# A change to a kernel

A Trainium2 kernel in Tile for eight cores. Each change is traced through the code before it is run; then its result is given, and at the end why.

## The inputs

From the reference program:

~~~python
D_MODEL = 1024
BATCH = 1
SEQ = 512
DEPTH = 1
CTX_LEN = 256
GRID_W = 64
EPS = 1e-6
DN_HEADS = 8
DN_DK = 128
DN_DV = 128
DN_QK = DN_HEADS * DN_DK
DN_V = DN_HEADS * DN_DV
DN_CONV = 3
DN_CHUNK = 64
ATTN_HEADS = 8
ATTN_KV_HEADS = 2
ATTN_GROUP = ATTN_HEADS // ATTN_KV_HEADS
ATTN_DH = 128
ATTN_Q = ATTN_HEADS * ATTN_DH
ATTN_KV = ATTN_KV_HEADS * ATTN_DH
Q_BLOCK = 128
ROPE_THETA = 10000.0
ROPE_FREQS = ATTN_DH // 4
FFN_HIDDEN = 2816
FFN_RES_WEIGHT = 0.5
N_MOD = 9
IN_SIZES = (2 * DN_QK + DN_V, DN_V, 4 * DN_HEADS, ATTN_Q, 2 * ATTN_KV, 2 * D_MODEL)
IN_W = 2 * DN_QK + DN_V + DN_V + 4 * DN_HEADS + ATTN_Q + 2 * ATTN_KV + 2 * D_MODEL
kernel_name = 'hybrid_deltanet_gqa_macaron_prefix_block'
_drawn_inputs = setup_float32
def setup_float32(seed: int = 0) -> dict:
    key = jax.random.key(0)
    ks = jax.random.split(key, 28)
    f32 = jnp.float32
    def nrm(i, shape, std):
        return std * jax.random.normal(ks[i], shape, f32)
    def gain(i, shape):
        return 1.0 + 0.1 * jax.random.normal(ks[i], shape, f32)
    dt = jnp.exp(jax.random.uniform(ks[15], (DEPTH, 2, DN_HEADS), f32, math.log(1e-3), math.log(1e-1)))
    return {
        'x': nrm(0, (BATCH, SEQ, D_MODEL), 1.0),
        'c': nrm(1, (BATCH, D_MODEL), 1.0),
        'ctx': nrm(2, (BATCH, CTX_LEN, D_MODEL), 1.0),
        'c_ctx': nrm(3, (D_MODEL,), 1.0),
        'w_mod': nrm(4, (DEPTH, D_MODEL, N_MOD * D_MODEL), 0.5 * D_MODEL ** -0.5),
        'b_mod': nrm(5, (DEPTH, N_MOD * D_MODEL), 0.01),
        'ffn1_pre': gain(6, (DEPTH, D_MODEL)),
        'ffn1_post': gain(7, (DEPTH, D_MODEL)),
        'ffn1_w_gu': nrm(8, (DEPTH, D_MODEL, 2 * FFN_HIDDEN), D_MODEL ** -0.5),
        'ffn1_w_down': nrm(9, (DEPTH, FFN_HIDDEN, D_MODEL), FFN_HIDDEN ** -0.5),
        'mix_pre': gain(10, (DEPTH, D_MODEL)),
        'mix_post': gain(11, (DEPTH, D_MODEL)),
        'w_in': nrm(12, (DEPTH, D_MODEL, IN_W), D_MODEL ** -0.5),
        'dn_conv': nrm(13, (DEPTH, DN_CONV, 2 * DN_QK + DN_V), DN_CONV ** -0.5),
        'dn_a_log': jnp.log(jax.random.uniform(ks[14], (DEPTH, 2, DN_HEADS), f32, 1.0, 16.0)),
        'dn_dt_bias': dt + jnp.log(-jnp.expm1(-dt)),
        'dn_out_norm': gain(16, (DEPTH, DN_DV)),
        'w_dn_out': nrm(17, (DEPTH, DN_V, D_MODEL), DN_V ** -0.5),
        'attn_q_norm': gain(18, (DEPTH, ATTN_DH)),
        'attn_k_norm': gain(19, (DEPTH, ATTN_DH)),
        'w_attn_out': nrm(20, (DEPTH, ATTN_Q, D_MODEL), ATTN_Q ** -0.5),
        'w_out': nrm(21, (DEPTH, D_MODEL, D_MODEL), D_MODEL ** -0.5),
        'ffn2_pre': gain(22, (DEPTH, D_MODEL)),
        'ffn2_post': gain(23, (DEPTH, D_MODEL)),
        'ffn2_w_gu': nrm(24, (DEPTH, D_MODEL, 2 * FFN_HIDDEN), D_MODEL ** -0.5),
        'ffn2_w_down': nrm(25, (DEPTH, FFN_HIDDEN, D_MODEL), FFN_HIDDEN ** -0.5),
    }
def setup_float32(seed=0):
    import zlib
    import numpy as np
    out = dict(_drawn_inputs(seed))
    spreads = {}
    factors = {'b_mod': 3.823,
     'ffn1_post': 3.426,
     'attn_q_norm': 8.0,
     'attn_k_norm': 8.0,
     'ffn2_pre': 2.87,
     'ffn2_post': 3.91,
     'dn_out_norm': 3.493}
    for name, (base, spread) in spreads.items():
        noise = np.random.default_rng([zlib.crc32(name.encode()), seed]).standard_normal(out[name].shape)
        drawn = base * np.exp(spread * noise) if base else spread * noise
        out[name] = jnp.asarray(drawn.astype(out[name].dtype))
    for name, factor in factors.items():
        out[name] = (out[name] * factor).astype(out[name].dtype)
    return out
def setup_inputs():
    return {k: jnp.asarray(v).astype(jnp.bfloat16) for k, v in setup_float32(0).items()}
~~~

## The kernel

This version passes the check below. Parts that the changes do not touch are left out, as marked.

~~~python
import math
import numpy as np
import ml_dtypes
import concourse.bass as bass
from concourse import mybir
AF = mybir.ActivationFunctionType
ALU = mybir.AluOpType
AX = mybir.AxisListType
BF = mybir.dt.bfloat16
F32 = mybir.dt.float32
G8 = [list(range(8))]
EPS = 1e-6
# ... lines 13 to 15 left out
GR = [("c", 32, 256, 0, 1), ("x", 48, 384, 32, 0), ("y", 16, 128, 80, 0)]
def input_shard_spec():
    return {}
def _tables():
# ... lines 20 to 29 left out
    for lv in range(7):
        s = 1 << lv
# ... lines 32 to 40 left out
    c1 = np.concatenate([ident, sel], 1)
# ... lines 42 to 48 left out
    return c1.astype(ml_dtypes.bfloat16), c2.astype(ml_dtypes.bfloat16), cs
def kernel(tc, ins, outs):
    nc = tc.nc
    V, A, T, PL, SP = nc.vector, nc.scalar, nc.tensor, nc.gpsimd, nc.sync
    pid = nc.partition_id()
    out = outs[0]
    c1n, c2n, csn = _tables()
    c1d = nc.inline_tensor(c1n, name="cst1")
# ... lines 57 to 59 left out
    def dep(a, b):
        tc.add_manual_dep(a.ins, b.ins.name, SYNC, reason="order")
    from contextlib import ExitStack
    es = ExitStack()
    with es:
        sb = es.enter_context(tc.sbuf_pool(name="sb", bufs=1))
# ... lines 66 to 72 stand in the diff
        def wt(shape, dt, name, bufs=2):
            return wk.tile(shape, dt, name=name, tag=name, bufs=bufs)
        c1 = st([128, 144], BF, "c1")
        c2 = st([128, 5 * 128 + 14 * 128], BF, "c2")
        cs = st([128, 2, 512], F32, "cs")
        ident = c1[:, 0:128]
        sel = c1[:, 128:144]
# ... lines 80 to 82 left out
        LM = c2[:, 640:640 + 14 * 128].rearrange("p (l d i) -> p l d i", l=7, d=2)
        early = st([128, 2816], BF, "early")
        xo = early[0:96, 0:1024]
        er = st([26, 128], BF, "er")
        fr = st([59, 128], BF, "fr")
# ... lines 88 to 90 left out
        def kv(t, k, n, o=0):
            return t[:, o:o + k * n].rearrange("p (k n) -> p k n", k=k)
        wm = kv(W1, 8, 1152)
        wat = kv(W1, 8, 1024)
        wgu2, wd2 = kv(W1, 8, 704), kv(W1, 3, 1024, 5632)
        wgu1, wd1 = kv(W2, 8, 704), kv(W2, 3, 1024, 5632)
        wdn = kv(W2, 8, 1024)
        win = W3[:].rearrange("p (k a n) -> p k a n", k=8, a=9)
        wou = kv(W3, 8, 1024)
        wba32 = st([128, 8, 32], BF, "wba32")
# ... lines 101 to 116 stand in the diff
            if len(loads) >= 3:
                dep(d, loads[-3])
            loads.append(d)
            return d
        def ld_gu(w, src):
            s = src[0].rearrange("(k p) n -> p k n", p=128)
            for kk in range(0, 8, 4):
                ld(w[:, kk:kk + 4, 0:HS], s[:, kk:kk + 4, bass.ds(pid * HS, HS)])
                ld(w[:, kk:kk + 4, HS:2 * HS], s[:, kk:kk + 4, bass.ds(pid * HS + HID, HS)])
        def ld_d(w, src):
            s = src[0]
            ld(w[:, 0:2, :], s[bass.ds(pid * HS, 256), :].rearrange("(h p) n -> p h n", p=128))
            ld(w[0:96, 2, :], s[bass.ds(pid * HS + 256, 96), :])
        ld_gu(wgu1, ins["ffn1_w_gu"])
        ld_d(wd1, ins["ffn1_w_down"])
        for k0 in range(0, 8, 2):
            ld(wm[:, k0:k0 + 2, 256:1152], wmd[:, k0:k0 + 2, bass.ds(pid * 896 + 2048, 896)])
        r0 = 0
# ... lines 135 to 141 stand in the diff
        for nm in ("ffn1_post", "mix_pre", "mix_post", "ffn2_pre", "ffn2_post"):
            ldrow(nm, 8, ins[nm][0].rearrange("(k p) -> k p", p=128))
        for q in range(3):
            ldrow("cv%d" % q, 3, ins["dn_conv"][0, :, bass.ds(pid * 128 + q * 1024, 128)])
        for nm in ("dn_out_norm", "attn_q_norm", "attn_k_norm"):
            ldrow(nm, 1, ins[nm][0:1, :])
        ld(c2[:], c2d[:, :])
        wi = ins["w_in"][0].rearrange("(k p) n -> p k n", p=128)
        kvh = pid // 4
        cols = {"q": pid * 128, "k": pid * 128 + 1024, "v": pid * 128 + 2048, "z": pid * 128 + 3072,
                "qa": pid * 128 + 4128, "ka": kvh * 128 + 5152, "va": kvh * 128 + 5408}
        WI = {"k": 0, "v": 1, "ka": 2, "va": 3, "q": 4, "z": 5, "qa": 6, "g0": 7, "g1": 8}
        for nm in ("k", "v"):
# ... lines 155 to 162 stand in the diff
        ld(win[:, 4:8, 7:9, :].rearrange("p k a n -> p k (a n)"), wi[:, 4:8, bass.ds(pid * 256 + 5664, 256)])
        ld(cs[:].rearrange("p a t -> p (a t)"), csd[:, :])
        def ld_out(w, nm):
            s = ins[nm][0].rearrange("(r p) n -> p r n", p=128)
# ... lines 167 to 169 left out
        V.tensor_copy(out=idf[:], in_=ident[0:4, 0:4])
# ... lines 171 to 176 left out
        onesd = st([128, 128], BF, "onesd")
        V.memset(onesd[:], 1.0 / 128)
        onesk = st([128, 128], BF, "onesk")
        V.memset(onesk[:], 128.0)
        epsc = st([128, 1], F32, "epsc")
        V.memset(epsc[:], EPS)
        epsq = st([128, 1], F32, "epsq")
        V.memset(epsq[:], EPS * 128)
        epsl = epsc
        A.preload_act_table_set("natural_log_exp_and_others")
        agx = [st([128, 8, 8, g[1]], BF, "agx" + g[0]) for g in GR]
# ... lines 188 to 191 left out
        rc1 = st([128, 8, 3, 64], BF, "rc1")
        rc2 = st([128, 8, 64], BF, "rc2")
        R2 = st([128, 6144], BF, "R2")
        agh2 = R2[:, 0:4096].rearrange("p (R c t) -> p R c t", R=8, c=8)
        h0s = [kv(R2, 8, g[2], o) for g, o in zip(GR, (0, 2048, 5120))]
        rcw = [rcv[j][:] for j in range(4)]
        fin = [rcv[4][:], rcv[5][:], R2[:, 4096:5120], R2[:, 5120:6144]]
        shared = [t[:] for t in (*agx, md0, md1, *rcv, rc1, rc2, R2)]
        cc = es.enter_context(tc.collective(replica_groups=G8, shared_outs=shared, sems=25))
        semi = [0]
        def xchg(dst, src, **how):
            s = cc.sems[semi[0]]
            semi[0] += 1
            inc = cc.remote_dma_broadcast_einops(dst, src, remote_sem=s, **how)
            cc.wait_inc(s, inc, acquire=[dst])
        pe = bank("B", BF)
        T.transpose(pe[:, 0:26], er[:], ident[0:26, 0:26])
        eT = st([128, 26], F32, "eT")
        V.tensor_copy(out=eT[:], in_=pe[:, 0:26])
        sg = st([128, 16], F32, "sg")
        A.activation(out=sg[:], in_=eT[:, 0:16], func=AF.Exp, scale=-1.0)
        A.activation(out=sg[:], in_=sg[:], func=AF.Ln, bias=1.0)
        A.activation(out=sg[:], in_=sg[:], func=AF.Exp, scale=-1.0)
        csT = st([128, 2, 8], BF, "csT")
        V.tensor_tensor(out=csT[:].rearrange("p v k -> p (v k)"), in0=sg[:], in1=eT[:, 0:16], op=ALU.mult)
        pm = bank("B")
# ... lines 218 to 221 left out
        V.tensor_tensor(out=m0[:], in0=pm[:, 0:4].rearrange("p (b v) -> p b v", b=2),
                        in1=eT[:, 16:18].unsqueeze(2).broadcast_to([128, 2, 2]), op=ALU.add)
        xT = st([128, 8, 96], BF, "xT")
        px = bank("B", BF)
# ... lines 226 to 228 left out
        V.tensor_copy(out=xT[:], in_=pxv)
        sqx = kv(early, 8, 96, 1024)
        A.activation(out=sqx, in_=pxv, func=AF.Square)
        def rstd(sq, n, ones, eps, nm, K=8):
            p = bank("B")
            for k in range(K):
                T.matmul(p[:, 0:n], lhsT=ones[:], rhs=sq[k], start=(k == 0), stop=(k == K - 1))
            r = wt([128, 512], F32, "rst")
            A.activation(out=r[:, 0:n], in_=p[:, 0:n], func=AF.Ln, bias=eps[:])
            A.activation(out=r[:, 0:n], in_=r[:, 0:n], func=AF.Exp, scale=-0.5)
            return r
        r = rstd([sqx[:, c, :] for c in range(8)], 96, onesm, epsc, "r0")
        for gi, (gn, n, N, o0, mv) in enumerate(GR):
            xh = kv(early, 8, n, 1792 + o0 * 8)
            V.tensor_tensor(out=xh, in0=xT[:, :, o0:o0 + n], in1=r[:, o0:o0 + n].unsqueeze(1).broadcast_to([128, 8, n]), op=ALU.mult)
            xchg(agx[gi][:], xh, repeat="R p c t -> S p R c t")
            if gi == 0:
                xchg(md0[:], m0[:], repeat="R p b v -> S p R b v")
        md0v = md0[:].rearrange("p R b v -> p (R b) v")
        sc1 = st([128, 8, 2], F32, "sc1")
        V.tensor_scalar_add(out=sc1[:], in0=md0v[:, 8:16, :], scalar1=1.0)
# ... lines 250 to 257 stand in the diff
                    T.matmul(pb[0:hs, 0:N], lhsT=w[:, k, HS + h0:HS + h0 + hs], rhs=rhs(k), start=(k == 0), stop=(k == 7))
                e = wt([128, 512], F32, "f32t", 4)
                A.activation(out=e[0:hs, 0:N], in_=pa[0:hs, 0:N], func=AF.Exp, scale=-1.0)
                A.activation(out=e[0:hs, 0:N], in_=e[0:hs, 0:N], func=AF.Ln, bias=1.0)
                A.activation(out=e[0:hs, 0:N], in_=e[0:hs, 0:N], func=AF.Exp, scale=-1.0)
# ... lines 263 to 271 stand in the diff
                    V.tensor_copy(out=y[:, 0:512], in_=p[:])
                else:
                    A.copy(out=y[:, 512:1024], in_=p[:])
            xchg(dst, y[:], rearrange="R (S t) f -> S (R t) f")
        def reduce_to(p, rc, o0, n):
            for c in range(8):
                T.matmul(p[:, c, o0:o0 + 16], lhsT=rc[:, c * 128:c * 128 + 128], rhs=sel, start=True, stop=True)
# ... lines 279 to 285 stand in the diff
            V.tensor_tensor(out=t[:, :, 0:n], in0=yv, in1=r[:, 0:n].unsqueeze(1).broadcast_to([128, 8, n]), op=ALU.mult)
# ... lines 287 to 293 stand in the diff
            V.tensor_tensor(out=t[:, :, 0:n], in0=xv, in1=r[:, 0:n].unsqueeze(1).broadcast_to([128, 8, n]), op=ALU.mult)
            V.tensor_tensor(out=t[:, :, 0:n], in0=t[:, :, 0:n], in1=bc8(sc, n), op=ALU.mult)
            V.tensor_tensor(out=hout, in0=t[:, :, 0:n], in1=bc8(sh, n), op=ALU.add)
        actb = st([128, 2304], BF, "actb")
        act1 = [kv(actb, 3, g[2], o) for g, o in zip(GR, (0, 768, 1920))]
        def gu_group(gi):
            gn, n, N, o0, mv = GR[gi]
            J = n // 16
            for c in range(8):
                src = agx[gi][:, :, c, :].rearrange("p R (j t) -> p j R t", t=16)
                dst = h0s[gi][:, c, :].rearrange("p (j R t) -> p j R t", j=J, t=16)
                V.tensor_scalar(out=dst, in0=src, scalar1=sc1[:, c, mv:mv + 1], scalar2=md0v[:, c, mv:mv + 1], op0=ALU.mult, op1=ALU.add)
            ffn_gu(wgu1, lambda k: h0s[gi][:, k, :], N, act1[gi])
        TJ = [0, 2, 5, 6]
        def down_group(gi):
# ... lines 309 to 315 stand in the diff
            for k in range(8):
                T.matmul(pm2[:, 2 * b:2 * b + 2], lhsT=wm[:, k, 256 + b * 128:384 + b * 128], rhs=csT[:, :, k], start=(k == 0), stop=(k == 7))
        pf = bank("B", BF)
        T.transpose(pf[:, 0:59], fr[:], ident[0:59, 0:59])
        fT = st([128, 59], F32, "fT")
        V.tensor_copy(out=fT[:], in_=pf[:, 0:59])
        m1 = st([128, 7, 2], F32, "m1")
        V.tensor_tensor(out=m1[:], in0=pm2[:, 0:14].rearrange("p (b v) -> p b v", b=7),
                        in1=fT[:, 0:7].unsqueeze(2).broadcast_to([128, 7, 2]), op=ALU.add)
        ld_out(wat, "w_attn_out")
        xchg(md1[:], m1[:], repeat="R p b v -> S p R b v")
# ... lines 327 to 329 left out
        def fcol(nm):
            return fT[:, frow[nm]:frow[nm] + 8].unsqueeze(2).broadcast_to([128, 8, 2])
        def mk_scale(i, nm, mode, name):
            t = st([128, 8, 2], F32, name)
            if mode == "one":
                V.tensor_scalar_add(out=t[:], in0=mod(i), scalar1=1.0)
                V.tensor_tensor(out=t[:], in0=t[:], in1=fcol(nm), op=ALU.mult)
            else:
                V.scalar_tensor_tensor(out=t[:], in0=mod(i), scalar=mode, in1=fcol(nm), op0=ALU.mult, op1=ALU.mult)
# ... lines 339 to 345 left out
        def post_group(gi):
            gn, n, N, o0, mv = GR[gi]
            py = bank("B")
            pv = py[:].rearrange("p (c t) -> p c t", c=8)[:, :, 0:n]
            for j in range(n // 16):
                reduce_to(pv, rcv[TJ[gi] + j], j * 16, n)
            norm_res(pv, n, onesm, gp1[:, :, mv], xT[:, :, o0:o0 + n], x1T[:, :, o0:o0 + n], "p1" + gn)
# ... lines 353 to 365 stand in the diff
        for q in range(3):
            for j in range(3):
                V.tensor_scalar(out=dg[:, q * 3 + j, :], in0=ident, scalar1=fT[:, frow["cv%d" % q] + j:frow["cv%d" % q] + j + 1], scalar2=None, op0=ALU.mult)
        nA = st([128, 2], F32, "nA")
        A.activation(out=nA[:], in_=alg[:], func=AF.Exp)
        V.tensor_scalar(out=nA[:], in0=nA[:], scalar1=-1.0, scalar2=None, op0=ALU.mult)
        dtf = st([128, 2], F32, "dtf")
        V.tensor_copy(out=dtf[:], in_=dtb[:])
        uc = kv(early, 2, 258)
        ux = kv(early, 3, 514, 516)
        V.memset(uc[:, :, 0:1], 0.0)
        V.memset(uc[:, :, 257:258], 0.0)
# ... lines 378 to 391 stand in the diff
            p = bank(tag)
            for k in range(8):
                T.matmul(p[:, 0:N], lhsT=win[:, k, WI[nm], :], rhs=agh[gi][:, :, k, :], start=(k == 0), stop=(k == 7))
            return p
        def proj_ba(gi):
            N = GR[gi][2]
# ... lines 398 to 400 left out
            V.tensor_copy(out=bas[:, AOFF[gi]:AOFF[gi] + N], in_=p[0:4, 0:N])
        def proj_kvq(gi):
            N = GR[gi][2]
            for i, nm in enumerate(("k", "v") if gi == 0 else ("k", "v", "q")):
                p = proj(gi, nm)
                if gi == 0:
                    d = uc[:, i, 1:257]
                else:
                    o = 1 + AOFF[gi] - 256
                    d = ux[:, i, o:o + N]
# ... lines 411 to 414 left out
        def permuted(buf, gi, extra=None):
# ... lines 416 to 433 stand in the diff
                T.transpose(q[:, t * 128:t * 128 + 128], vf[:, t * 128:t * 128 + 128], ident)
            V.tensor_copy(out=vat[:, t0:t0 + nt, :].rearrange("p t d -> p (t d)"), in_=q[:, 0:N])
        def sigm(src, N, dst, bufs=2):
            A.activation(out=dst, in_=src, func=AF.Exp, scale=-1.0)
            A.activation(out=dst, in_=dst, func=AF.Ln, bias=1.0)
            A.activation(out=dst, in_=dst, func=AF.Exp, scale=-1.0)
        def proj_rest(gi):
# ... lines 441 to 449 stand in the diff
            V.scalar_tensor_tensor(out=zs[:, o:o + N], in0=e[:, 0:N], scalar=fT[:, frow["dn_out_norm"]:frow["dn_out_norm"] + 1], in1=p[:, 0:N], op0=ALU.mult, op1=ALU.mult)
            for i in range(2):
                p = proj(gi, "g%d" % i)
                e = wt([128, 512], F32, "f32t", 4)
                A.activation(out=e[:, 0:N], in_=p[:, 0:N], func=AF.Exp, scale=-1.0)
                A.activation(out=e[:, 0:N], in_=e[:, 0:N], func=AF.Ln, bias=1.0)
                A.activation(out=permuted(snd1[:, :, 1 + i, :], gi), in_=e[:, 0:N].rearrange("p (S t) -> p S t", S=8), func=AF.Exp, scale=-1.0)
        def batch_pre(bi, u, off, x):
            R = {}
            nq = 3 if x else 2
            pc0 = bank("A")
            pc1 = bank("A")
            def conv(p, o, i, q):
                for j in range(3):
                    T.matmul(p[:, o:o + 256], lhsT=dg[:, q * 3 + j, :], rhs=u[:, i, off + j:off + j + 256], start=(j == 0), stop=(j == 2))
            conv(pc0, 0, 0, 1)
            w0 = 256
            if x:
                conv(pc0, 256, 2, 0)
                w0 = 512
# ... lines 470 to 488 stand in the diff
                A.activation(out=rf[:, 256:512], in_=pn[:, 256:512], func=AF.Ln, bias=epsq[:])
            A.activation(out=rk[:, 0:w0], in_=rf[:, 0:w0], func=AF.Exp, scale=-0.5)
            kq = wt([128, 512], BF, "dnkq")
            V.tensor_tensor(out=kq[:, 0:w0], in0=s[:, 0:w0], in1=rk[:, 0:w0], op=ALU.mult)
            R["kT"] = kq[:, 0:256].rearrange("p (t i) -> p t i", t=2)
            R["qT"] = kq[:, 256:512].rearrange("p (t i) -> p t i", t=2)
            R["vT"] = vT[:].rearrange("p (t i) -> p t i", t=2)
            return R
        def batch_gates(off):
            R = {}
            pb = bank("B")
            for t in range(2):
                T.transpose(pb[:, 4 * t:4 * t + 4], bas[:, off + t * 128:off + t * 128 + 128], idf[:])
            pbv = pb[:, 0:8].rearrange("p (t m d) -> p t m d", t=2, m=2)
# ... lines 503 to 505 left out
            V.tensor_tensor(out=gx[:], in0=pbv[:, :, 1, :], in1=dtf[:].unsqueeze(1).broadcast_to([128, 2, 2]), op=ALU.add)
            ab = wt([128, 2, 2], F32, "g_ab")
            V.scalar_tensor_tensor(out=ab[:], in0=gx[:], scalar=-1.0, in1=gx[:], op0=ALU.mult, op1=ALU.max)
            A.activation(out=ab[:], in_=ab[:], func=AF.Exp, scale=-1.0)
# ... lines 510 to 512 left out
            V.tensor_tensor(out=gb[:], in0=gx[:], in1=nA[:].unsqueeze(1).broadcast_to([128, 2, 2]), op=ALU.mult)
            pg = bank("B")
# ... lines 515 to 535 left out
            pd = bank("B")
            for t in range(2):
                for d in range(2):
                    o = (2 * t + d) * 128
                    T.matmul(pd[:, o:o + 128], lhsT=gb[:, t, d:d + 1].broadcast_to([128, 128]), rhs=U[d], start=True, stop=False)
                    T.matmul(pd[:, o:o + 128], lhsT=ident, rhs=MK[d], start=False, stop=True)
            E = wt([128, 2, 2, 128], BF, "g_E", 1)
            for t in range(2):
                for d in range(2):
                    o = (2 * t + d) * 128
# ... lines 546 to 557 stand in the diff
                        T.matmul(p[:, o:o + 128], lhsT=col[:, t, d:d + 1].broadcast_to([128, 128]), rhs=ident, start=True, stop=True)
# ... lines 559 to 579 stand in the diff
            V.tensor_tensor(out=kdc[:], in0=bcd(ptv[:, :, 1, :]), in1=sc(g["kd"]), op=ALU.mult)
# ... lines 581 to 593 stand in the diff
            T.matmul(pY[:].rearrange("p (q i) -> p q i", q=4), lhsT=ident, rhs=id4, start=True, stop=False, skip_group_check=True)
            T.matmul(pY[:], lhsT=ident, rhs=LTm[0][:].rearrange("p t d i -> p (t d i)"), start=False, stop=True, skip_group_check=True)
# ... lines 596 to 601 stand in the diff
            V.tensor_copy(out=Yf, in_=pY[:])
            for lv in range(1, 7):
                pP = bank("B")
                for q, (t, d) in enumerate(prob):
                    T.matmul(pP[:, q * 128:q * 128 + 128], lhsT=LTm[lv][:, t, d, :], rhs=X[:, t, d, :], start=True, stop=True)
# ... lines 607 to 610 left out
                last = lv == 6
                for q, (t, d) in enumerate(prob):
                    o = q * 128
                    if not last:
                        T.matmul(pX[:, o:o + 128], lhsT=Y[:, t, d, :], rhs=Pm[:, t, d, :], start=False, stop=True, skip_group_check=True)
                    T.matmul(pY[:, o:o + 128], lhsT=Pm[:, t, d, :], rhs=Y[:, t, d, :], start=False, stop=True, skip_group_check=True)
# ... lines 617 to 645 stand in the diff
                    T.matmul(pQ[:, o:o + 128], lhsT=uw[:, t, d, 1, :], rhs=AT[:, t, d, :], start=False, stop=True)
# ... lines 647 to 653 stand in the diff
            T.matmul(p[:, 0:128], lhsT=R["kdc"][:, t, d, :], rhs=R["uw"][:, t, d, 0, :], start=True, stop=(S is None))
            if S is None:
                V.tensor_copy(out=Sn[:], in_=p[:, 0:128])
            else:
                T.matmul(p[:, 0:128], lhsT=R["GT"][:, t, d, :], rhs=S[:], start=False, stop=True)
                V.scalar_tensor_tensor(out=Sn[:], in0=S[:], scalar=R["dc"][:, t, d:d + 1], in1=p[:, 0:128], op0=ALU.mult, op1=ALU.add)
            return Sn
        kTr = st([128, 768], BF, "kTr")
        qTr = st([128, 512], BF, "qTr")
        def rope(dst, xw, r, c0, N):
            pr = bank("B")
            T.matmul(pr[:, 0:N], lhsT=rotT, rhs=xw, start=True, stop=True)
            t1 = wt([128, 512], F32, "f32t", 4)
            PL.tensor_tensor(out=t1[:, 0:N], in0=xw, in1=cs[:, 0, c0:c0 + N], op=ALU.mult)
            t2 = wt([128, 512], F32, "f32t", 4)
# ... lines 669 to 688 stand in the diff
            T.matmul(p0[:], lhsT=qTr[:, j * 128:j * 128 + 128], rhs=kTr[:, 0:512], start=True, stop=True)
            T.matmul(p1[:, 0:256], lhsT=qTr[:, j * 128:j * 128 + 128], rhs=kTr[:, 512:768], start=True, stop=True)
            mx = wt([128, 4], F32, "amx")
            V.reduce_max(out=mx[:, 0:1], in_=p0[:], axis=AX.X)
            V.reduce_max(out=mx[:, 1:2], in_=p1[:, 0:256], axis=AX.X)
# ... lines 694 to 697 left out
            A.activation(out=pr[:, 0:512], in_=p0[:], func=AF.Exp, scale=SC, bias=mx[:, 3:4], accum_out=sm[:, 0:1])
            A.activation(out=pr[:, 512:768], in_=p1[:, 0:256], func=AF.Exp, scale=SC, bias=mx[:, 3:4], accum_out=sm[:, 1:2])
            V.tensor_tensor(out=sm[:, 2:3], in0=sm[:, 0:1], in1=sm[:, 1:2], op=ALU.add)
# ... lines 701 to 711 stand in the diff
        def attn_out():
            p = bank("A")
            for k in range(6):
# ... lines 715 to 751 stand in the diff
        SB = [Sb]
        for R, t in ((R1, 1), (R1, 0), (R0, 1)):
            SB.append(step(R, t, 1, SB[-1]))
# ... lines 755 to 761 stand in the diff
            o = po[:, j * 128:j * 128 + 128]
            T.matmul(o, lhsT=R["uw"][:, t, 0, 0, :], rhs=R["AT"][:, t, 0, :], start=True, stop=False)
# ... lines 764 to 777 stand in the diff
                for k in range(8):
                    T.matmul(p[:, c * 64:c * 64 + 64], lhsT=w[:, k, c * 128:c * 128 + 128], rhs=rhs(k), start=(k == 0), stop=(k == 7))
            return p[:].rearrange("p (c t) -> p c t", c=8)
        pya = mm64(wat, lambda k: rc1[:, k, 0, :])
        mg = wt([128, 512], F32, "f32t", 4)[:].rearrange("p (c t) -> p c t", c=8)
        gv = rc1[:, :, 1:3, :]
        for rr in range(4):
            V.tensor_tensor(out=mg[:, 2 * rr:2 * rr + 2, :], in0=gv[:, 4 + rr], in1=pya[:, 2 * rr:2 * rr + 2, :], op=ALU.mult)
        ld_gu(wgu2, ins["ffn2_w_gu"])
        ld_d(wd2, ins["ffn2_w_down"])
        pyd = mm64(wdn, lambda k: rc2[:, k, :])
# ... lines 789 to 800 stand in the diff
        for hf in range(2):
# ... lines 802 to 804 left out
        for j in range(4):
            py = bank("B")
# ... lines 807 to 809 left out
            norm_res(pv, 16, onesm, gp3[:, :, 0], x2T[:, :, j * 16:j * 16 + 16], x3[:], "pf")
# ... lines 811 to 817 stand in the diff
            if j < 3:
# ... lines 819 to 823 left out
            SP.dma_start(out=dst, in_=fin[j])
~~~

## The check

Each version is built for the chip and then run in the instruction-level simulator with its race detector on. The run must end, and the outputs must be finite and agree with the reference within bounds. A version can fail by a data race, a semaphore race, a deadlock, NaN or inf, wrong values, a read of memory that it has not written, or a refusal by the build. The simulator fills memory that was never written with NaN and refuses most reads of bytes that still belong to an earlier tile. Tile gives a tile its slot at its first write; tiles of one tag take their slots in the order in which the code first writes them, while other ready work may be reordered; a deadlock over slots is found when the kernel is built.

## Change 1, to the kernel above

~~~diff
--- before.py
+++ after.py
@@ -66,7 +66,7 @@
         wk = es.enter_context(tc.sbuf_pool(name="wk", bufs=2))
         ps = es.enter_context(tc.psum_pool(name="ps", bufs=1))
         def bank(tag, dt=F32):
-            n = {"A": 3, "B": 3, "X": 2}[tag]
+            n = {"A": 2, "B": 2, "X": 4}[tag]
             return ps.tile([128, 512 if dt == F32 else 1024], dt, tag=tag, bufs=n, name="ps" + tag)
         def st(shape, dt, name):
             return sb.tile(shape, dt, name=name)
@@ -101,16 +101,16 @@
         wba = st([128, 8, 4], BF, "wba")
         dtb = st([128, 2], BF, "dtb")
         alg = st([128, 2], BF, "alg")
-        SP.dma_start(out=c1[:], in_=c1d[:, :])
         SP.dma_start(out=early[0:32, 0:1024], in_=ins["ctx"][0, bass.ds(pid * 32, 32), :])
         SP.dma_start(out=early[32:80, 0:1024], in_=ins["x"][0, bass.ds(pid * 48, 48), :])
         SP.dma_start(out=early[80:96, 0:1024], in_=ins["x"][0, bass.ds(pid * 16 + 384, 16), :])
+        A.dma_start(out=c1[:], in_=c1d[:, :])
         A.dma_start(out=er[0:8, :], in_=ins["c"][0].rearrange("(k p) -> k p", p=128))
         A.dma_start(out=er[8:16, :], in_=ins["c_ctx"].rearrange("(k p) -> k p", p=128))
-        A.dma_start(out=er[16:18, :], in_=ins["b_mod"][0, bass.ds(pid * 256, 256)].rearrange("(k p) -> k p", p=128))
-        A.dma_start(out=er[18:26, :], in_=ins["ffn1_pre"][0].rearrange("(k p) -> k p", p=128))
         wmd = ins["w_mod"][0].rearrange("(k p) n -> p k n", p=128)
         SP.dma_start(out=wm[:, :, 0:256], in_=wmd[:, :, bass.ds(pid * 256, 256)])
+        A.dma_start(out=er[18:26, :], in_=ins["ffn1_pre"][0].rearrange("(k p) -> k p", p=128))
+        A.dma_start(out=er[16:18, :], in_=ins["b_mod"][0, bass.ds(pid * 256, 256)].rearrange("(k p) -> k p", p=128))
         loads = []
         def ld(o, i):
             d = SP.dma_start(out=o, in_=i)
@@ -135,7 +135,7 @@
         frow = {}
         def ldrow(name, n, src):
             nonlocal r0
-            A.dma_start(out=fr[r0:r0 + n, :], in_=src)
+            SP.dma_start(out=fr[r0:r0 + n, :], in_=src)
             frow[name] = r0
             r0 += n
         ldrow("b", 7, ins["b_mod"][0, bass.ds(pid * 896 + 2048, 896)].rearrange("(k p) -> k p", p=128))
@@ -155,8 +155,8 @@
             ld(win[:, :, WI[nm], :], wi[:, :, bass.ds(cols[nm], 128)])
         ld(wba32[:], wi[:, :, 4096:4128])
         with nc.allow_non_contiguous_dma(reason="tiny"):
-            A.dma_start(out=dtb[:], in_=ins["dn_dt_bias"][0, :, bass.ds(pid, 1)].rearrange("a b -> (a b)").partition_broadcast(128))
-            A.dma_start(out=alg[:], in_=ins["dn_a_log"][0, :, bass.ds(pid, 1)].rearrange("a b -> (a b)").partition_broadcast(128))
+            SP.dma_start(out=dtb[:], in_=ins["dn_dt_bias"][0, :, bass.ds(pid, 1)].rearrange("a b -> (a b)").partition_broadcast(128))
+            SP.dma_start(out=alg[:], in_=ins["dn_a_log"][0, :, bass.ds(pid, 1)].rearrange("a b -> (a b)").partition_broadcast(128))
         for nm in ("ka", "va", "q", "z", "qa"):
             ld(win[:, :, WI[nm], :], wi[:, :, bass.ds(cols[nm], 128)])
         ld(win[:, 0:4, 7:9, :].rearrange("p k a n -> p k (a n)"), wi[:, 0:4, bass.ds(pid * 256 + 5664, 256)])
@@ -250,8 +250,9 @@
         V.tensor_tensor(out=sc1[:], in0=sc1[:], in1=eT[:, 18:26].unsqueeze(2).broadcast_to([128, 8, 2]), op=ALU.mult)
         def ffn_gu(w, rhs, N, act):
             for h, (h0, hs) in enumerate(HT):
-                pa = bank("A")
-                pb = bank("A")
+                tg = "XA"[h % 2]
+                pa = bank(tg)
+                pb = bank(tg)
                 for k in range(8):
                     T.matmul(pa[0:hs, 0:N], lhsT=w[:, k, h0:h0 + hs], rhs=rhs(k), start=(k == 0), stop=(k == 7))
                 for k in range(8):
@@ -263,9 +264,9 @@
                 V.tensor_tensor(out=e[0:hs, 0:N], in0=e[0:hs, 0:N], in1=pa[0:hs, 0:N], op=ALU.mult)
                 V.tensor_tensor(out=act[0:hs, h, 0:N], in0=e[0:hs, 0:N], in1=pb[0:hs, 0:N], op=ALU.mult)
         def ffn_down(w, act, j, dst):
-            y = wt([128, 1024], BF, "ysend", 2)
+            y = wt([128, 1024], BF, "ysend", 4)
             for hf in range(2):
-                p = bank("A")
+                p = bank("X")
                 for h, (h0, hs) in enumerate(HT):
                     T.matmul(p[:], lhsT=act[0:hs, h, j * 128:j * 128 + 128], rhs=w[0:hs, h, hf * 512:hf * 512 + 512], start=(h == 0), stop=(h == 2))
                 if hf == 0:
@@ -279,7 +280,7 @@
         def bc8(ap, n):
             return ap.unsqueeze(2).broadcast_to([128, 8, n])
         def norm_res(yv, n, ones, gcol, xres, xnew, nm):
-            sq = wt([128, 512], BF, "b1", 5)[:].rearrange("p (c t) -> p c t", c=8)
+            sq = wt([128, 512], BF, "b1", 7)[:].rearrange("p (c t) -> p c t", c=8)
             A.activation(out=sq[:, :, 0:n], in_=yv, func=AF.Square)
             r = rstd([sq[:, c, 0:n] for c in range(8)], n, ones, epsc, nm)
             t = wt([128, 512], F32, "f32t", 4)[:].rearrange("p (c t) -> p c t", c=8)
@@ -287,7 +288,7 @@
             V.tensor_tensor(out=t[:, :, 0:n], in0=t[:, :, 0:n], in1=bc8(gcol, n), op=ALU.mult)
             V.tensor_tensor(out=xnew, in0=t[:, :, 0:n], in1=xres, op=ALU.add)
         def norm_mod(xv, n, sc, sh, hout, nm):
-            sq = wt([128, 512], BF, "b1", 5)[:].rearrange("p (c t) -> p c t", c=8)
+            sq = wt([128, 512], BF, "b1", 7)[:].rearrange("p (c t) -> p c t", c=8)
             A.activation(out=sq[:, :, 0:n], in_=xv, func=AF.Square)
             r = rstd([sq[:, c, 0:n] for c in range(8)], n, onesm, epsc, nm)
             t = wt([128, 512], F32, "f32t", 4)[:].rearrange("p (c t) -> p c t", c=8)
@@ -309,7 +310,6 @@
             for j in range(GR[gi][1] // 16):
                 ffn_down(wd1, act1[gi], j, rcv[TJ[gi] + j][:])
         gu_group(0)
-        gu_group(1)
         down_group(0)
         pm2 = bank("B")
         for b in range(7):
@@ -353,13 +353,13 @@
             hs = st([128, 8, n], BF, "hs" + gn)
             norm_mod(x1T[:, :, o0:o0 + n], n, sc2[:, :, mv], mod(3)[:, :, mv], hs[:], "p2" + gn)
             xchg(agh[gi][:], hs[:], repeat="R p c t -> S p R c t")
-        gu_group(2)
+        gu_group(1)
         post_group(0)
         down_group(1)
+        gu_group(2)
         down_group(2)
         ld_out(wdn, "w_dn_out")
         post_group(1)
-        post_group(2)
         V.tensor_copy(out=wba[:].rearrange("p k m -> p (k m)"),
                       in_=wba32[:].rearrange("p k (m h) -> p (k m) h", h=8)[:, :, bass.ds(pid, 1)].rearrange("p q h -> p (q h)"))
         dg = st([128, 9, 128], BF, "dg")
@@ -378,14 +378,10 @@
         V.memset(ux[:, :, 0:1], 0.0)
         V.memset(ux[:, :, 513:514], 0.0)
         bas = st([4, 768], F32, "bas")
-        xq = st([128, 512], BF, "xq")
-        sqq = st([128, 512], BF, "sqq")
-        xk = st([128, 768], BF, "xk")
-        sqk = st([128, 768], BF, "sqk")
         vat = st([128, 6, 128], BF, "vat")
         zs = st([128, 512], BF, "zs")
-        snd1 = st([128, 8, 3, 64], BF, "snd1")
-        snd2 = st([128, 8, 64], BF, "snd2")
+        snd1 = actb[:, 0:1536].rearrange("p (S a t) -> p S a t", S=8, a=3)
+        snd2 = kv(actb, 8, 64, 1536)
         AOFF = [0, 256, 640]
         def proj(gi, nm, tag="A"):
             N = GR[gi][2]
@@ -416,18 +412,28 @@
             n = GR[gi][1]
             t0 = 0 if gi == 1 else 48
             return buf[:, :, t0:t0 + n]
+        def proj_norm(gi, nm, gain):
+            N = GR[gi][2]
+            p = proj(gi, nm)
+            xw = wt([128, 512], BF, "b1", 7)
+            sq = wt([128, 512], BF, "b1", 7)
+            A.activation(out=xw[:, 0:N], in_=p[:, 0:N], func=AF.Copy, scale=fT[:, frow[gain]:frow[gain] + 1])
+            A.activation(out=sq[:, 0:N], in_=p[:, 0:N], func=AF.Square)
+            return xw, rstd([sq[:, 0:N]], N, onesd, epsc, "ak", K=1)
         def proj_ka(gi):
             N = GR[gi][2]
             o = AOFF[gi]
-            p = proj(gi, "ka")
-            A.activation(out=xk[:, o:o + N], in_=p[:, 0:N], func=AF.Copy, scale=fT[:, frow["attn_k_norm"]:frow["attn_k_norm"] + 1])
-            A.activation(out=sqk[:, o:o + N], in_=p[:, 0:N], func=AF.Square)
+            xw, r = proj_norm(gi, "ka", "attn_k_norm")
+            if gi == 0:
+                V.tensor_tensor(out=kTr[:, 0:N], in0=xw[:, 0:N], in1=r[:, 0:N], op=ALU.mult)
+            else:
+                rope(kTr[:, o:o + N], xw[:, 0:N], r[:, 0:N], o - 256, N)
         def proj_va(gi):
             N = GR[gi][2]
             t0 = AOFF[gi] // 128
             nt = N // 128
             p = proj(gi, "va")
-            vf = wt([128, 512], BF, "b1", 5)
+            vf = wt([128, 512], BF, "b1", 7)
             A.copy(out=vf[:, 0:N], in_=p[:, 0:N])
             q = bank("B", BF)
             for t in range(nt):
@@ -441,9 +447,8 @@
             N = GR[gi][2]
             n = GR[gi][1]
             o = AOFF[gi] - 256
-            p = proj(gi, "qa")
-            A.activation(out=xq[:, o:o + N], in_=p[:, 0:N], func=AF.Copy, scale=fT[:, frow["attn_q_norm"]:frow["attn_q_norm"] + 1])
-            A.activation(out=sqq[:, o:o + N], in_=p[:, 0:N], func=AF.Square)
+            xw, r = proj_norm(gi, "qa", "attn_q_norm")
+            rope(qTr[:, o:o + N], xw[:, 0:N], r[:, 0:N], o, N)
             p = proj(gi, "z")
             e = wt([128, 512], F32, "f32t", 4)
             sigm(p[:, 0:N], N, e[:, 0:N])
@@ -470,19 +475,19 @@
             conv(pc1, 0, 1, 2)
             e = wt([128, 512], F32, "f32t", 4)
             sigm(pc0[:, 0:w0], w0, e[:, 0:w0])
-            s = wt([128, 512], BF, "b1", 5)
+            s = wt([128, 512], BF, "b1", 7)
             V.tensor_tensor(out=s[:, 0:w0], in0=e[:, 0:w0], in1=pc0[:, 0:w0], op=ALU.mult)
             e2 = wt([128, 512], F32, "f32t", 4)
             sigm(pc1[:, 0:256], 256, e2[:, 0:256])
             vT = wt([128, 256], BF, "dnv")
             V.tensor_tensor(out=vT[:], in0=e2[:, 0:256], in1=pc1[:, 0:256], op=ALU.mult)
-            sq = wt([128, 512], BF, "b1", 5)
+            sq = wt([128, 512], BF, "b1", 7)
             A.activation(out=sq[:, 0:w0], in_=s[:, 0:w0], func=AF.Square)
             pn = bank("B")
             T.matmul(pn[:, 0:256], lhsT=ones1[:], rhs=sq[:, 0:256], start=True, stop=True)
             if x:
                 T.matmul(pn[:, 256:512], lhsT=onesk[:], rhs=sq[:, 256:512], start=True, stop=True)
-            rk = wt([128, 512], BF, "b1", 5)
+            rk = wt([128, 512], BF, "b1", 7)
             rf = wt([128, 512], F32, "f32t", 4)
             A.activation(out=rf[:, 0:256], in_=pn[:, 0:256], func=AF.Ln, bias=epsc[:])
             if x:
@@ -546,12 +551,11 @@
                     A.activation(out=E[:, t, d, :], in_=pd[:, o:o + 128], func=AF.Exp, bias=ngc[:, t, d:d + 1])
             R.update(be=be, nbe=nbe, kd=kd, dc=dc, nbb=nbb, egb=egb, E=E)
             return R
-        def batch_solve(bi, S, g, x):
-            R = {}
+        def batch_solve(S, g, x, R):
             kT, vT, qT = S["kT"], S["vT"], S["qT"]
             E = g["E"]
             def rowbc(col):
-                p = bank("B")
+                p = bank("X")
                 for t in range(2):
                     for d in range(2):
                         o = (2 * t + d) * 128
@@ -559,21 +563,21 @@
                 return p[:].rearrange("p (t d i) -> p t d i", t=2, d=2)
             def bcd(ap):
                 return ap.unsqueeze(2).broadcast_to([128, 2, 2, 128])
-            kb = wt([128, 512], BF, "b1", 5)[:].rearrange("p (t d i) -> p t d i", t=2, d=2)
+            kb = wt([128, 512], BF, "b1", 7)[:].rearrange("p (t d i) -> p t d i", t=2, d=2)
             V.tensor_tensor(out=kb, in0=rowbc(g["nbb"]), in1=bcd(kT), op=ALU.mult)
-            pG = bank("B")
+            pG = bank("X")
             for t in range(2):
                 T.matmul(pG[:, t * 256:t * 256 + 256], lhsT=kT[:, t, :], rhs=kb[:, t].rearrange("p d i -> p (d i)"), start=True, stop=True)
-            LT = wt([128, 512], BF, "b1", 5)[:].rearrange("p (t d i) -> p t d i", t=2, d=2)
+            LT = wt([128, 512], BF, "b1", 7)[:].rearrange("p (t d i) -> p t d i", t=2, d=2)
             V.tensor_tensor(out=LT, in0=pG[:].rearrange("p (t d i) -> p t d i", t=2, d=2), in1=E[:], op=ALU.mult)
-            pt = bank("B", BF)
+            pt = bank("X", BF)
             for t in range(2):
                 T.transpose(pt[:, t * 256:t * 256 + 128], vT[:, t, :], ident)
                 T.transpose(pt[:, t * 256 + 128:t * 256 + 256], kT[:, t, :], ident)
             ptv = pt[:, 0:512].rearrange("p (t a i) -> p t a i", t=2, a=2)
             def sc(col):
                 return col[:].unsqueeze(3).broadcast_to([128, 2, 2, 128])
-            vk = wt([128, 2, 2, 2, 128], BF, "d_vk", 1)
+            vk = wt([128, 2, 2, 2, 128], BF, "d_vk", 2)
             kdc = wt([128, 2, 2, 128], BF, "d_kdc", 3)
             V.tensor_tensor(out=vk[:, :, :, 0, :], in0=bcd(ptv[:, :, 0, :]), in1=sc(g["be"]), op=ALU.mult)
             V.tensor_tensor(out=vk[:, :, :, 1, :], in0=bcd(ptv[:, :, 1, :]), in1=sc(g["nbe"]), op=ALU.mult)
@@ -581,13 +585,13 @@
             LTf = None
             LTm = []
             for lv in range(7):
-                m = wt([128, 2, 2, 128], BF, "d_LM", 3)
-                PL.tensor_tensor(out=m[:], in0=LT, in1=LM[:, lv].unsqueeze(1).broadcast_to([128, 2, 2, 128]), op=ALU.mult)
+                m = wt([128, 2, 2, 128], BF, "d_LM", 6)
+                (V if lv < 2 or not x else PL).tensor_tensor(out=m[:], in0=LT, in1=LM[:, lv].unsqueeze(1).broadcast_to([128, 2, 2, 128]), op=ALU.mult)
                 LTm.append(m)
             pX = bank("X")
             pY = bank("X")
-            X = wt([128, 2, 2, 128], BF, "d_X", 1)
-            Y = wt([128, 2, 2, 128], BF, "d_Y", 1)
+            X = wt([128, 2, 2, 128], BF, "d_X", 2)
+            Y = wt([128, 2, 2, 128], BF, "d_Y", 2)
             prob = [(t, d) for t in range(2) for d in range(2)]
             id4 = ident.unsqueeze(1).broadcast_to([128, 4, 128])
             T.matmul(pX[:].rearrange("p (q i) -> p q i", q=4), lhsT=ident, rhs=id4, start=True, stop=False, skip_group_check=True)
@@ -596,6 +600,7 @@
             for q, (t, d) in enumerate(prob):
                 o = q * 128
                 T.matmul(pX[:, o:o + 128], lhsT=LTm[0][:, t, d, :], rhs=ident, start=False, stop=True, skip_group_check=True)
+            yield
             Xf = X[:].rearrange("p t d i -> p (t d i)")
             Yf = Y[:].rearrange("p t d i -> p (t d i)")
             A.copy(out=Xf, in_=pX[:])
@@ -617,29 +622,30 @@
                 if not last:
                     A.copy(out=Xf, in_=pX[:])
                 V.tensor_copy(out=Yf, in_=pY[:])
+                yield
             uw = wt([128, 2, 2, 2, 128], BF, "d_uw", 3)
             for t in range(2):
-                p = bank("B")
+                p = bank("X")
                 for d in range(2):
                     T.matmul(p[:, d * 256:d * 256 + 256], lhsT=Y[:, t, d, :], rhs=vk[:, t, d].rearrange("p a i -> p (a i)"), start=True, stop=True)
                 f = uw[:, t].rearrange("p d a i -> p (d a i)")
                 A.copy(out=f[:, 0:256], in_=p[:, 0:256])
                 V.tensor_copy(out=f[:, 256:512], in_=p[:, 256:512])
-            pGT = bank("B")
+            pGT = bank("X")
             for q, (t, d) in enumerate(prob):
                 T.matmul(pGT[:, q * 128:q * 128 + 128], lhsT=uw[:, t, d, 1, :], rhs=kdc[:, t, d, :], start=True, stop=True)
             GT = wt([128, 2, 2, 128], BF, "d_GT", 3)
             A.copy(out=GT[:].rearrange("p t d i -> p (t d i)"), in_=pGT[:])
             R.update(uw=uw, GT=GT, kdc=kdc, dc=g["dc"])
             if x:
-                pq = bank("B")
+                pq = bank("X")
                 for t in range(2):
                     T.matmul(pq[:, t * 128:t * 128 + 128], lhsT=kT[:, t, :], rhs=qT[:, t, :], start=True, stop=True)
                 AT = wt([128, 2, 2, 128], BF, "d_AT", 2)
                 V.tensor_tensor(out=AT[:], in0=bcd(pq[:, 0:256].rearrange("p (t i) -> p t i", t=2)), in1=E[:], op=ALU.mult)
-                qd = wt([128, 512], BF, "b1", 5)[:].rearrange("p (t d i) -> p t d i", t=2, d=2)
+                qd = wt([128, 512], BF, "b1", 7)[:].rearrange("p (t d i) -> p t d i", t=2, d=2)
                 V.tensor_tensor(out=qd, in0=rowbc(g["egb"]), in1=bcd(qT), op=ALU.mult)
-                pQ = bank("B")
+                pQ = bank("X")
                 for q, (t, d) in enumerate(prob):
                     o = q * 128
                     T.matmul(pQ[:, o:o + 128], lhsT=ident, rhs=qd[:, t, d, :], start=True, stop=False)
@@ -647,7 +653,7 @@
                 Qp = wt([128, 2, 2, 128], BF, "d_Qp", 2)
                 A.copy(out=Qp[:].rearrange("p t d i -> p (t d i)"), in_=pQ[:])
                 R.update(AT=AT, Qp=Qp)
-            return R
+            yield
         def step(R, t, d, S):
             Sn = wt([128, 128], BF, "d_S%d" % d, 6)
             p = bank("B")
@@ -669,20 +675,8 @@
             V.tensor_tensor(out=t2[:, 0:N], in0=pr[:, 0:N], in1=cs[:, 1, c0:c0 + N], op=ALU.mult)
             PL.tensor_tensor(out=t1[:, 0:N], in0=t1[:, 0:N], in1=t2[:, 0:N], op=ALU.add)
             V.tensor_tensor(out=dst, in0=t1[:, 0:N], in1=r, op=ALU.mult)
-        def attn_qk(gi):
-            N = GR[gi][2]
-            o = AOFF[gi]
-            r = rstd([sqk[:, o:o + N]], N, onesd, epsc, "ak", K=1)
-            if gi == 0:
-                V.tensor_tensor(out=kTr[:, 0:N], in0=xk[:, 0:N], in1=r[:, 0:N], op=ALU.mult)
-            else:
-                rope(kTr[:, o:o + N], xk[:, o:o + N], r[:, 0:N], o - 256, N)
-                o -= 256
-                r = rstd([sqq[:, o:o + N]], N, onesd, epsc, "aq", K=1)
-                rope(qTr[:, o:o + N], xq[:, o:o + N], r[:, 0:N], o, N)
         SC = 128 ** -0.5
-        pTr = st([128, 3072], BF, "pT")
-        pT = kv(pTr, 6, 512)
+        pT = kv(R2, 6, 512)
         def attn_tile(j):
             p0 = bank("A")
             p1 = bank("A")
@@ -701,11 +695,11 @@
             V.reciprocal(out=sm[:, 3:4], in_=sm[:, 2:3])
             di = wt([128, 128], BF, "adi")
             V.tensor_scalar(out=di[:], in0=ident, scalar1=sm[:, 3:4], scalar2=None, op0=ALU.mult)
-            q0 = bank("A")
+            q0 = bank("X")
             for b in range(4):
                 T.matmul(q0[:, b * 128:b * 128 + 128], lhsT=pr[:, b * 128:b * 128 + 128], rhs=di[:], start=True, stop=True)
             A.copy(out=pT[:, 0:4, j * 128:j * 128 + 128], in_=q0[:].rearrange("p (b q) -> p b q", b=4))
-            q1 = bank("A")
+            q1 = bank("X")
             for b in range(2):
                 T.matmul(q1[:, b * 128:b * 128 + 128], lhsT=pr[:, 512 + b * 128:640 + b * 128], rhs=di[:], start=True, stop=True)
             V.tensor_copy(out=pT[:, 4:6, j * 128:j * 128 + 128], in_=q1[:, 0:256].rearrange("p (b q) -> p b q", b=2))
@@ -715,37 +709,38 @@
                 T.matmul(p[:], lhsT=vat[:, k, :], rhs=pT[:, k, :], start=(k == 0), stop=(k == 5))
             for gi, (a, b) in ((1, (0, 384)), (2, (384, 512))):
                 A.copy(out=permuted(snd1[:, :, 0, :], gi), in_=p[:, a:b].rearrange("p (S t) -> p S t", S=8))
+        def run(*gens):
+            gens = list(gens)
+            while gens:
+                gens = [g for g in gens if next(g, "end") != "end"]
+        def solve(off, u, uo, x):
+            R = {}
+            ga = batch_gates(off)
+            pre = batch_pre("", u, uo, x)
+            return R, batch_solve(pre, ga, x, R)
         proj_ba(0)
         proj_kvq(0)
-        proj_ka(0)
-        proj_va(0)
-        ga = batch_gates(0)
-        pre = batch_pre("c", uc, 0, False)
-        Rc = batch_solve("c", pre, ga, False)
+        Rc, gen = solve(0, uc, 0, False)
+        run(gen)
         Sf = step(Rc, 0, 0, None)
         Sf = step(Rc, 1, 0, Sf)
         Sb = step(Rc, 1, 1, None)
         Sb = step(Rc, 0, 1, Sb)
-        attn_qk(0)
+        proj_ka(0)
+        proj_va(0)
+        post_group(2)
         proj_ba(1)
         proj_kvq(1)
-        ga = batch_gates(256)
-        pre = batch_pre("x0", ux, 0, True)
-        R0 = batch_solve("x0", pre, ga, True)
+        R0, gen0 = solve(256, ux, 0, True)
         proj_ba(2)
         proj_kvq(2)
-        ga = batch_gates(512)
-        pre = batch_pre("x1", ux, 256, True)
-        R1 = batch_solve("x1", pre, ga, True)
-        proj_ka(1)
-        proj_va(1)
-        proj_rest(1)
-        proj_ka(2)
-        proj_va(2)
-        proj_rest(2)
+        R1, gen1 = solve(512, ux, 256, True)
+        run(gen0, gen1)
+        for gi in (1, 2):
+            proj_ka(gi)
+            proj_va(gi)
+            proj_rest(gi)
         ld_out(wou, "w_out")
-        attn_qk(1)
-        attn_qk(2)
         SF = [Sf]
         for R, t in ((R0, 0), (R0, 1), (R1, 0)):
             SF.append(step(R, t, 0, SF[-1]))
@@ -755,7 +750,7 @@
         for j in range(4):
             attn_tile(j)
         attn_out()
-        xchg(rc1[:], snd1[:], rearrange="R p S a t -> S p R a t")
+        xchg(rc1[:], snd1, rearrange="R p S a t -> S p R a t")
         po = bank("B")
         for j in range(4):
             R, t = (R0, j) if j < 2 else (R1, j - 2)
@@ -764,14 +759,14 @@
             T.matmul(o, lhsT=R["uw"][:, t, 1, 0, :], rhs=R["AT"][:, t, 1, :], start=False, stop=False)
             T.matmul(o, lhsT=SF[j][:], rhs=R["Qp"][:, t, 0, :], start=False, stop=False)
             T.matmul(o, lhsT=SB[3 - j][:], rhs=R["Qp"][:, t, 1, :], start=False, stop=True)
-        sqo = wt([128, 512], BF, "b1", 5)
+        sqo = wt([128, 512], BF, "b1", 7)
         A.activation(out=sqo[:], in_=po[:], func=AF.Square)
         r = rstd([sqo[:]], 512, onesd, epsc, "ro", K=1)
         V.tensor_tensor(out=zs[:], in0=zs[:], in1=r[:], op=ALU.mult)
         for gi, (a, b) in ((1, (0, 384)), (2, (384, 512))):
-            V.tensor_tensor(out=permuted(snd2[:], gi), in0=po[:, a:b].rearrange("p (S t) -> p S t", S=8),
+            V.tensor_tensor(out=permuted(snd2, gi), in0=po[:, a:b].rearrange("p (S t) -> p S t", S=8),
                             in1=zs[:, a:b].rearrange("p (S t) -> p S t", S=8), op=ALU.mult)
-        xchg(rc2[:], snd2[:], rearrange="R p S t -> S p R t")
+        xchg(rc2[:], snd2, rearrange="R p S t -> S p R t")
         def mm64(w, rhs, tag="B"):
             p = bank(tag)
             for c in range(8):
@@ -789,12 +784,12 @@
         mg2 = wt([128, 512], F32, "f32t", 4)[:].rearrange("p (c t) -> p c t", c=8)
         for rr in range(4):
             V.tensor_tensor(out=mg2[:, 2 * rr:2 * rr + 2, :], in0=gv[:, rr], in1=pyd[:, 2 * rr:2 * rr + 2, :], op=ALU.mult)
-        mgb = kv(pTr, 8, 64)
+        mgb = kv(R2, 8, 64, 4096)
         V.tensor_tensor(out=mgb, in0=mg, in1=mg2, op=ALU.add)
         py = mm64(wou, lambda k: mgb[:, k, :])
         x2T = st([128, 8, 64], F32, "x2T")
         norm_res(py, 64, onesm, gm[:, :, 0], x1T[:, :, 32:96], x2T[:], "pm")
-        h2 = kv(pTr, 8, 64, 512)
+        h2 = kv(R2, 8, 64, 4608)
         norm_mod(x2T[:], 64, sc3[:, :, 0], mod(6)[:, :, 0], h2, "pm2")
         xchg(agh2, h2, repeat="R p c t -> S p R c t")
         act2 = [kv(actb, 3, 256, 768 * i) for i in range(2)]
@@ -811,7 +806,7 @@
             pt = bank("B", BF)
             for c in range(8):
                 T.transpose(pt[0:16, c * 128:c * 128 + 128], x3[:, c, :], ident)
-            fs = wt([128, 1024], BF, "ysend", 2)
+            fs = wt([128, 1024], BF, "ysend", 4)
             V.tensor_copy(out=fs[0:16, 0:512], in_=pt[0:16, 0:512])
             A.copy(out=fs[0:16, 512:1024], in_=pt[0:16, 512:1024])
             xchg(fin[j], fs[0:16, :], repeat="R p f -> S (R p) f")
~~~

### Trace

1. The diff, hunk by hunk.
 - `bank`: PSUM slots go from A3/B3/X2 to A2/B2/X4, still 8 banks.
 - Startup DMAs: `c1` and small rows change queue or order. `fr`, `dtb`, `alg` move to SP.
 - `ffn_gu`: `tg = "XA"[h % 2]`. `ffn_down`: `ysend` 2 to 4 slots, bank X.
 - `b1` goes from 5 to 7 slots, at every use.
 - `gu_group(1)`, `gu_group(2)` and `post_group(2)` move later.
 - `xq`, `sqq`, `xk`, `sqk` go. `snd1`, `snd2` become views of `actb`.
 - `proj_norm` is new; `attn_qk` folds into `proj_ka` and `proj_rest`.
 - `batch_solve` becomes a generator with yields. Its banks move from B to X; `d_vk`, `d_X`, `d_Y` get 2 slots, `d_LM` 6; some masks move to V.
 - `pT`, `mgb`, `h2` become views of `R2`. `q0`, `q1` use X.
 - Driver: `run(gen0, gen1)` interleaves the two x solves.

2. Startup. The `xo` part of `early`, `c1`, `er` and `fr` are still written in full (er rows 0:8, 8:16, 16:18, 18:26) before `T.transpose(pe[:, 0:26], er[:], ...)` in code order. Tile sets the waits from the tile accesses, so the queue does not matter. Closed.

3. PSUM, tag A with 2 slots. `batch_pre` holds `pc0` and `pc1` and opens no third A. `attn_tile` holds `p0` and `p1`, and its `q0`, `q1` are now X. `ffn_gu` uses X, A, X for h = 0, 1, 2, with two tiles open each time. Two slots suffice.

4. PSUM, tag B with 2 slots. `post_group` holds `py` while `rstd` takes one more: two. `po` plus the `rstd` tile for `sqo`: two. `pm2` and `pf`: two. In `batch_gates`, `pb`, `pg` and `pd` have readers in lines left out, so that place cannot be settled from the printed lines.

5. Is `actb` free when `snd1` is written? `act1` spans columns 0 to 2304, and `snd1` covers 0:1536, `snd2` 1536:2048. The last `act1` reader is `ffn_down(wd1, act1[gi], ...)` in `down_group(2)`, coded before `proj_rest`. Same tile, so Tile orders the write after the read where their columns overlap. Later `act2` covers 0:1536; it needs `agh2`, which follows both sends causally.

6. Can a peer's write into `R2` hit `pT`? `pT` takes columns 0:3072 and `agh2` 0:4096. A peer sends `h2` only after its `rc1` wait, and `rc1` carries this core's `snd1`, whose attention part comes from `attn_out`, the reader of `pT`. So the arrival is behind the read. `mgb` is 4096:4608 and `h2` 4608:5120; `fin[2]` is 4096:5120, and its sender has first received every core's `ffn_down` result, each of which needed `h2`. Ordered.

7. New names: `proj_ka(0)` writes `kTr`, and `kTr = st(...)` and `rope` are both defined before the driver lines. `proj_norm` reads its own `p` and tiles written before it. No unwritten read here.

8. Tag X in `run(gen0, gen1)`. Round 1 opens in code order row broadcast, `pG`, `pt`, `pX`, `pY` for gen0, then the same five for gen1. With `pX0` and `pY0` held, two slots remain for gen1's three short tiles, then for `pX1`, `pY1`. Four slots just suffice; after level 6 they free for `uw`.

9. Tag `d_LM` in the same run. `m = wt([128, 2, 2, 128], BF, "d_LM", 6)` runs for seven levels before the first `yield`, and each mask lives until its reader. Writing M0[l] for gen0 and M1[l] for gen1, the first-write order is M0[0] to M0[6], then M1[0] to M1[6]: 14 tiles over 6 slots.

10. Readers: level 0 is read by the `pX` and `pY` matmuls of part one. Every other level is read only by `T.matmul(pP[...], lhsT=LTm[lv][:, t, d, :], ...)`, where `pP = bank("B")`. Slots by hand:
 - M0[0] to M0[5] fill all 6.
 - M0[6] waits for M0[0]; gen0's part one frees it.
 - M1[0] waits for M0[1]; gen0 level 1 frees it.
 - M1[1] waits for M0[2]; only gen0 level 2 frees it.
 - A middle case, M1[4], would wait for M0[5]; M1[6] would wait for M1[0].

11. Could the context solve already stall? There `run(gen)` has one generator: 7 masks, the seventh waiting on M[0], whose readers need only masks 0. All its masks are on V, yet M[6] waits on no later V work. That solve completes.

12. Could gen0 level 2 run ahead of gen1 level 1? `run` calls `next` on gen0 and then gen1 each round, and each level ends with `yield`. The B tiles therefore come in code order: pP0 level 1, pP1 level 1, pP0 level 2, pP1 level 2. Tiles of one tag are first written in code order, so pP0 level 2 cannot take its bank before pP1 level 1 has its first write.

13. The cycle. pP1 level 1 is written by a matmul reading M1[1]. M1[1] needs M0[2]'s slot. M0[2] is released after the matmuls into pP0 level 2. That tile's first write must follow pP1 level 1. Reordering other ready work breaks none of these four edges, and a second free B bank does not help, since the block is order and not space. Nor does the engine choice in `(V if lv < 2 or not x else PL)`: M1[0] and M1[1] are V writes behind the same slots.

14. Does some other release give M1[1] a slot? Before gen0 level 2, only M0[0] and M0[1] have had all their readers; M1[0] could be a third, once its part-one matmuls finish. Correction to step 10: if M1[0] is released early, its slot could go to M1[1], as the freed slot need not be M0[2]'s. M1[0]'s readers are the `pX1`, `pY1` matmuls, which need only M1[0] and X slots, so that release is reachable. Then M1[1] takes it, and pP1 level 1 can proceed.

15. Rerun with a free pool. Live after gen0 level 1: M0[2] to M0[6], five, plus one slot. M1[0] uses it, is freed by part one of gen1, then M1[1] uses it and gen1 level 1 frees it. Next in order is M1[2]; gen0 level 2 frees another, so gen1 level 2 proceeds; each later round frees more. The cycle of step 13 therefore stands only if slots rotate in a fixed order; with allocation from a free pool it opens.

16. Do the X slots stand up to the same test? `pX1` and `pY1` need two free slots besides `pX0` and `pY0`; `rowbc`, `pG` and `pt` of gen1 release after V reads that precede the masks or need only `be`, `nbe`, `kd`. `kdc` has 3 slots for three solves, `d_vk` 2: the context solve's `vk` is free by then. `b1`: `kb`, `LT` per solve, and `LT1` stays live until M1[6]; 7 slots cover both and nothing else takes `b1` meanwhile but `qd`. No stall.

17. Weighing. No race, stale read or illegal operand appears in the printed lines. The riskiest places are the `d_LM` slots under interleaving, which close through M1[0]'s own release by `T.matmul(pX[:, o:o + 128], lhsT=LTm[0][:, t, d, :], ...)`, and the reuse of `R2`, closed by the `rc1` exchange. The unseen B lifetimes in `batch_gates` and the tight `d_LM` margin leave deadlock as the main alternative. The forecast is a pass.

Verdict before the run: it passes the check (chance of passing: 66 in 100).

### Result

The version deadlocked.

~~~text
concourse.bass_interp.DeadlockException: Deadlock detected!
Tile g_E_1415 (needed by I-1416, InstActivation from kernel.py::551) is waiting for a slot of tag 'g_E' (without tag= or offset=, a tile's tag is its name) of pool 'wk' (bufs=1); all of that tag's slots are held by g_E_1288.
Tile psA_1883 (needed by I-1884, InstMatmult from kernel.py::390) is waiting for a slot of tag 'A' of pool 'ps' (bufs=2); all of that tag's slots are held by psA_1841, psA_1867.
Tile psX_1539 (needed by I-1543, InstMatmult from kernel.py::598) is waiting for a slot of tag 'X' of pool 'ps' (bufs=4); all of that tag's slots are held by psX_1491, psX_1492, psX_1509, psX_1538.
If the tiles on a line above must be live at the same time, raise bufs= for their tag or give some of them another tag.
Core 0, ins I-1417, InstActivation from kernel.py::551 deadlocked waiting for instruction I-1416, InstActivation from kernel.py::551 to start in instruction I-1417
Core 0, ins I-1418, InstActivation from kernel.py::551 deadlocked waiting for instruction I-1417, InstActivation from kernel.py::551 to start in instruction I-1418
Core 0, ins I-1513, InstTensorTensor from kernel.py::572 deadlocked waiting for instruction I-1417, InstActivation from kernel.py::551 to complete in instruction I-1513
Core 0, ins I-1513, InstTensorTensor from kernel.py::572 deadlocked waiting for instruction I-1418, InstActivation from kernel.py::551 to complete in instruction I-1513
Core 0, ins I-1513, InstTensorTensor from kernel.py::572 de
~~~

## Trying a fix

The message says that `g_E_1415`, written by I-1416 at line 551, waits for the only slot of tag `g_E`, held by `g_E_1288`. Both `solve` calls run `batch_gates` before `run(gen0, gen1)` starts, and with the two solves interleaved two x tiles `E` must live together. The generator form set this off. The first `E` is read last for `AT`, after gen0's six levels and behind `pq = bank("X")`. That X tile is first written after gen1's `psX_1539`, which waits for a slot. By the numbering, `psX_1491`, `psX_1492` are gen0's `pX`, `pY`, `psX_1538` is gen1's `pX`, and `psX_1509` is gen1's `pG`, whose reader I-1513 waits for I-1417 and I-1418, the second `E`. The cycle closes. `psA_1883` belongs to later projections. The last line is cut. The repair needs a second `g_E` slot; a fifth X slot would leave `AT` behind gen0's levels, which alternate with gen1's.

~~~diff
--- before.py
+++ after.py
@@ -545,5 +545,5 @@
                     T.matmul(pd[:, o:o + 128], lhsT=gb[:, t, d:d + 1].broadcast_to([128, 128]), rhs=U[d], start=True, stop=False)
                     T.matmul(pd[:, o:o + 128], lhsT=ident, rhs=MK[d], start=False, stop=True)
-            E = wt([128, 2, 2, 128], BF, "g_E", 1)
+            E = wt([128, 2, 2, 128], BF, "g_E", 2)
             for t in range(2):
                 for d in range(2):
~~~

With two slots the second `E` is written while the first waits for `AT`, so `LT` of gen1 frees `pG` and `pY` gets its bank. The context tile is free by then. The slot adds 1024 bytes per partition, while change 1 freed 15360 and added 13312, so the space fits. Remaining risks are the `d_LM` slots, likely open through the early release of `M1[0]`, gate tiles in left-out lines, and a race over `R2` or `actb` not reached before. A pass is more likely than not. Chance of passing: 70 in 100.

The patched version passed the check.

The run confirms that a second `g_E` slot removes the deadlock, and that no race, wrong value or second stall was hidden behind it; the patched version was not run on a chip. The patch cures the fault for the check. It gives up 1024 bytes per partition and keeps the interleaving and every other hunk of change 1. No other printed place needs mending. No run tested the other hunks alone.

## Why change 1 failed

The rule is that a tile keeps its slot until every access to it is done, and a one-slot tag can serve two solves only if the first one's last read can happen without the second one's tile. A generator body starts only at the first `next`, so both `batch_gates` calls come before any read of `E`.

Tag B's order closes the same cycle even with X slots to spare, together with the code order of tag X, which puts `pq` and so `AT` behind the levels. Without its own `E` the second solve has no `LT`, hence no masks and no operand for its level 1 `pP`. The first solve's level 2 `pP` follows that tile in code order, as step 12 says, so it never reaches `AT`.

In the passing kernel `R0` was solved completely before `batch_gates(512)`, so one slot was enough.

On a chip. The build stops while the instructions are being ordered, so no program exists and nothing reaches a chip.

The trace in hindsight. No step visited `g_E`. Step 1 noted that `d_vk`, `d_X` and `d_Y` get 2 slots, and never asked which other tile a solve holds across a `yield`. The line `E = wt([128, 2, 2, 128], BF, "g_E", 1)` is printed, and its two readers, `LT` and `AT`, stand on either side of the level loop; listing them against the two `solve` calls shows the stall.

Step 16's "No stall" is false: "`rowbc`, `pG` and `pt` of gen1 release after V reads that precede the masks or need only `be`, `nbe`, `kd`" overlooks that the `LT` read of `pG` needs `E`. Step 14 has the same gap: `M1[0]` is made from the second `LT`, so in the failing version the release that it calls reachable never comes. Step 15 builds on that release, and its later rounds never run there either. Step 1's "Its banks move from B to X" is too wide, since `pP` stays in B, as step 10 says. Step 8's "just suffice" relied on the release of `pG`. Step 4 shrank the gates question to bank B, and it is wrong that the reader of `pd` is left out: the printed activation that writes `E` reads it. Step 13's cycle over `d_LM` was rightly withdrawn, and the patched version keeps the same six `d_LM` slots.

To carry over. When a change turns a sequential block into interleaved generators, list each pool tile that its setup or one stage writes and a later stage reads. Check that its tag has a slot for every such tile that must be live at once, which is one per generator where the first one's last read cannot come without the second one's tile.
